# MLA key normalisation reworked: per-head key RMS computed as a broadcast row by a ones-matmul and a 512-wide row_rsqrt, replacing column sums, column rsqrt and diagonal-matmul broadcast

A Trainium2 kernel in Tile, reviewed for correctness before it was run.

## The reference

~~~python
import jax, jax.numpy as jnp
from jax import lax
import numpy as np
D_MODEL = 2048
BATCH = 1
SEQ = 256
DEPTH = 2
D_MIX = D_MODEL
GROUP = D_MIX // 4
MLA_HEADS = 4
MLA_NOPE = 128
MLA_ROPE = 64
MLA_V = GROUP // MLA_HEADS
MLA_QK = MLA_NOPE + MLA_ROPE
Q_LORA = 512
KV_LORA = 256
ROPE_BASE = 10000.0
ATT_BLOCK = 128
SC_WIDTH = GROUP
SC_K = 3
CF_WIDTH = GROUP
CF_K = 31
RET_HEADS = 4
RET_DV = GROUP // RET_HEADS
RET_DK = RET_DV // 2
RET_CHUNK = 128
D_FF = 5632
FFN_K = 3
PLE_DIM = 256
EPS = 1e-6
IN_SIZES = (Q_LORA, KV_LORA, MLA_ROPE,
            SC_WIDTH, SC_WIDTH, SC_WIDTH,
            CF_WIDTH, CF_WIDTH,
            RET_HEADS * RET_DK, RET_HEADS * RET_DK,
            RET_HEADS * RET_DV, RET_HEADS * RET_DV)
N_IN = sum(IN_SIZES)
kernel_name = "hybrid_parallel_mixer_block"
F32 = jnp.float32
def split_cols(z, sizes):
    idx = np.cumsum(np.array(sizes))[:-1].tolist()
    return jnp.split(z, idx, axis=-1)
def rmsnorm(x, g):
    xf = x.astype(F32)
    y = xf * lax.rsqrt(jnp.mean(xf * xf, axis=-1, keepdims=True) + EPS)
    return (y * g.astype(F32)).astype(x.dtype)
def layernorm(x, g, b):
    xf = x.astype(F32)
    mu = jnp.mean(xf, axis=-1, keepdims=True)
    xc = xf - mu
    y = xc * lax.rsqrt(jnp.mean(xc * xc, axis=-1, keepdims=True) + EPS)
    return (y * g.astype(F32) + b.astype(F32)).astype(x.dtype)
def causal_dwconv(x, w, b=None):
    K, C = w.shape
    y = lax.conv_general_dilated(x, w[:, None, :].astype(x.dtype), window_strides=(1,),
                                 padding=[(K - 1, 0)], dimension_numbers=('NWC', 'WIO', 'NWC'),
                                 feature_group_count=C)
    if b is not None:
        y = y + b.astype(y.dtype)
    return y
def rotate(x, pos, inv_freq):
    ang = pos.astype(F32)[:, :, None] * inv_freq[None, None, :]
    cos = jnp.cos(ang)[:, :, None, :]
    sin = jnp.sin(ang)[:, :, None, :]
    x1, x2 = jnp.split(x.astype(F32), 2, axis=-1)
    return jnp.concatenate([x1 * cos - x2 * sin, x2 * cos + x1 * sin], axis=-1).astype(x.dtype)
def causal_attention_blocked(q, k, v):
    B, S, H, Dq = q.shape
    Dv = v.shape[-1]
    nb = S // ATT_BLOCK
    scale = Dq ** -0.5
    qb = q.reshape(B, nb, ATT_BLOCK, H, Dq).transpose(1, 0, 2, 3, 4)
    k_idx = jnp.arange(S)
    def one_block(args):
        blk, qblk = args
        q_idx = blk * ATT_BLOCK + jnp.arange(ATT_BLOCK)
        s = jnp.einsum('bqhd,bkhd->bhqk', qblk, k, preferred_element_type=F32) * scale
        s = jnp.where(k_idx[None, :] <= q_idx[:, None], s, jnp.finfo(F32).min)
        pr = jax.nn.softmax(s, axis=-1)
        return jnp.einsum('bhqk,bkhd->bqhd', pr.astype(v.dtype), v)
    out = lax.map(one_block, (jnp.arange(nb), qb))
    return out.transpose(1, 0, 2, 3, 4).reshape(B, S, H, Dv)
def retention_chunkwise(q, k, v):
    B, S, H, dk = q.shape
    dv = v.shape[-1]
    C = RET_CHUNK
    n = S // C
    to_chunks = lambda t: t.astype(F32).reshape(B, n, C, H, t.shape[-1]).transpose(1, 0, 3, 2, 4)
    qc, kc, vc = to_chunks(q), to_chunks(k), to_chunks(v)
    lg = jnp.log(1.0 - 2.0 ** (-5.0 - jnp.arange(H, dtype=F32)))[:, None]
    idx = jnp.arange(C, dtype=F32)
    rel = idx[:, None] - idx[None, :]
    inner_decay = jnp.where(rel[None] >= 0, jnp.exp(lg[:, :, None] * rel[None]), 0.0)
    q_decay = jnp.exp(lg * (idx + 1.0))[None, :, :, None]
    k_decay = jnp.exp(lg * (C - 1.0 - idx))[None, :, :, None]
    chunk_decay = jnp.exp(lg[:, 0] * C)[None, :, None, None]
    def step(state, inp):
        qb, kb, vb = inp
        sc = jnp.einsum('bhqd,bhkd->bhqk', qb, kb) * inner_decay[None]
        inner = jnp.einsum('bhqk,bhkv->bhqv', sc, vb)
        cross = jnp.einsum('bhqd,bhdv->bhqv', qb, state) * q_decay
        new_state = state * chunk_decay + jnp.einsum('bhkd,bhkv->bhdv', kb * k_decay, vb)
        return new_state, inner + cross
    state0 = jnp.zeros((B, H, dk, dv), F32)
    _, out = lax.scan(step, state0, (qc, kc, vc))
    return out.transpose(1, 0, 3, 2, 4).reshape(B, S, H, dv)
def mla_group(zq, zkv, zkr, pos, g_qa, g_kva, w_q_up, w_kv_up, g_qn, g_kn):
    B, S, _ = zq.shape
    c_q = rmsnorm(zq, g_qa)
    c_kv = rmsnorm(zkv, g_kva)
    q = (c_q @ w_q_up).reshape(B, S, MLA_HEADS, MLA_QK)
    kv = (c_kv @ w_kv_up).reshape(B, S, MLA_HEADS, MLA_NOPE + MLA_V)
    k_nope, v = kv[..., :MLA_NOPE], kv[..., MLA_NOPE:]
    k_rope = jnp.broadcast_to(zkr[:, :, None, :], (B, S, MLA_HEADS, MLA_ROPE))
    k = jnp.concatenate([k_nope, k_rope], axis=-1)
    q = rmsnorm(q, g_qn)
    k = rmsnorm(k, g_kn)
    inv = ROPE_BASE ** (-jnp.arange(0, MLA_ROPE, 2, dtype=F32) / MLA_ROPE)
    q = jnp.concatenate([q[..., :MLA_NOPE], rotate(q[..., MLA_NOPE:], pos, inv)], axis=-1)
    k = jnp.concatenate([k[..., :MLA_NOPE], rotate(k[..., MLA_NOPE:], pos, inv)], axis=-1)
    o = causal_attention_blocked(q, k, v)
    return o.reshape(B, S, MLA_HEADS * MLA_V)
def retention_group(rq, rk, rv, rg, pos, g_ret):
    B, S, _ = rq.shape
    inv = 1.0 / (10000.0 ** jnp.linspace(0.0, 1.0, RET_DK // 2, dtype=F32))
    q = rotate(rq.reshape(B, S, RET_HEADS, RET_DK), pos, inv)
    k = rotate(rk.reshape(B, S, RET_HEADS, RET_DK), pos, inv) * (RET_DK ** -0.5)
    v = rv.reshape(B, S, RET_HEADS, RET_DV)
    o = retention_chunkwise(q, k, v)
    o = rmsnorm(o, g_ret).astype(rv.dtype)
    return jax.nn.silu(rg) * o.reshape(B, S, RET_HEADS * RET_DV)
def setup_inputs(seed: int = 0) -> dict:
    key = jax.random.key(seed)
    ks = jax.random.split(key, 32)
    L = DEPTH
    def w(i, shape, fan_in):
        return jax.random.normal(ks[i], shape, F32) * (fan_in ** -0.5)
    def gain(i, shape):
        return 1.0 + 0.02 * jax.random.normal(ks[i], shape, F32)
    def bias(i, shape):
        return 0.02 * jax.random.normal(ks[i], shape, F32)
    x = jax.random.normal(ks[0], (BATCH, SEQ, D_MODEL), F32)
    p = jax.random.normal(ks[1], (DEPTH, BATCH, SEQ, PLE_DIM), F32)
    offset = jax.random.randint(ks[2], (BATCH, 1), 0, 1024, dtype=jnp.int32)
    positions = jnp.arange(SEQ, dtype=jnp.int32)[None, :] + offset
    return {
        "x": x, "p": p, "positions": positions,
        "g_mix": gain(3, (L, D_MODEL)),
        "w_in": w(4, (L, D_MODEL, N_IN), D_MODEL),
        "g_qa": gain(5, (L, Q_LORA)),
        "g_kva": gain(6, (L, KV_LORA)),
        "w_q_up": w(7, (L, Q_LORA, MLA_HEADS * MLA_QK), Q_LORA),
        "w_kv_up": w(8, (L, KV_LORA, MLA_HEADS * (MLA_NOPE + MLA_V)), KV_LORA),
        "g_qn": gain(9, (L, MLA_QK)),
        "g_kn": gain(10, (L, MLA_QK)),
        "w_sc": w(11, (L, SC_K, SC_WIDTH), SC_K),
        "w_cf": w(12, (L, CF_K, CF_WIDTH), CF_K),
        "b_cf": bias(13, (L, CF_WIDTH)),
        "g_cf_ln": gain(14, (L, CF_WIDTH)),
        "b_cf_ln": bias(15, (L, CF_WIDTH)),
        "g_ret": gain(16, (L, RET_HEADS, RET_DV)),
        "w_o": w(17, (L, D_MIX, D_MODEL), D_MIX),
        "g_ffn": gain(18, (L, D_MODEL)),
        "w_up": w(19, (L, D_MODEL, 2 * D_FF), D_MODEL),
        "w_ffn_conv": w(20, (L, FFN_K, 2 * D_FF), FFN_K),
        "w_down": w(21, (L, D_FF, D_MODEL), D_FF),
        "g_pe": gain(22, (L, D_MODEL)),
        "w_pe": w(23, (L, PLE_DIM, D_MODEL), PLE_DIM),
        "w_pg": w(24, (L, D_MODEL, D_MODEL), D_MODEL),
    }
def reference(x, p, positions, g_mix, w_in, g_qa, g_kva, w_q_up, w_kv_up, g_qn, g_kn,
              w_sc, w_cf, b_cf, g_cf_ln, b_cf_ln, g_ret, w_o, g_ffn, w_up, w_ffn_conv,
              w_down, g_pe, w_pe, w_pg):
    for i in range(DEPTH):
        h = rmsnorm(x, g_mix[i])
        z = h @ w_in[i]
        (zq, zkv, zkr, sc_b, sc_c, sc_h, cf_a, cf_g, rq, rk, rv, rg) = split_cols(z, IN_SIZES)
        y_a = mla_group(zq, zkv, zkr, positions, g_qa[i], g_kva[i], w_q_up[i], w_kv_up[i],
                        g_qn[i], g_kn[i])
        y_b = sc_b * causal_dwconv(sc_c * sc_h, w_sc[i])
        u = causal_dwconv(cf_a * jax.nn.sigmoid(cf_g), w_cf[i], b_cf[i])
        y_c = jax.nn.silu(layernorm(u, g_cf_ln[i], b_cf_ln[i]))
        y_d = retention_group(rq, rk, rv, rg, positions, g_ret[i])
        y = jnp.concatenate([y_a, y_b, y_c, y_d], axis=-1) @ w_o[i]
        x = x + y
        uf = causal_dwconv(rmsnorm(x, g_ffn[i]) @ w_up[i], w_ffn_conv[i])
        gate, up = jnp.split(uf, 2, axis=-1)
        x = x + (jax.nn.silu(gate) * up) @ w_down[i]
        pe_gate = jax.nn.sigmoid(rmsnorm(x, g_pe[i]) @ w_pg[i])
        x = x + (p[i] @ w_pe[i]) * pe_gate
    return x
_drawn_inputs = setup_inputs
def setup_inputs(seed=0):
    import zlib
    import numpy as np
    out = dict(_drawn_inputs(seed))
    spreads = {}
    factors = {'g_qa': 8.0,
     'g_kva': 8.0,
     'g_qn': 8.0,
     'g_kn': 8.0,
     'b_cf': 3.418,
     'g_cf_ln': 6.663,
     'b_cf_ln': 7.727,
     'g_ret': 7.77,
     'g_ffn': 3.207,
     'g_pe': 134.795}
    for name, (base, spread) in spreads.items():
        noise = np.random.default_rng([zlib.crc32(name.encode()), seed]).standard_normal(out[name].shape)
        drawn = base * np.exp(spread * noise) if base else spread * noise
        out[name] = __import__('jax').numpy.asarray(drawn.astype(out[name].dtype))
    for name, factor in factors.items():
        out[name] = (out[name] * factor).astype(out[name].dtype)
    return out
~~~

## The kernel before

This version passed the check below.

Parts that the change does not touch are left out, as marked.

~~~python
from collections import deque
from contextlib import ExitStack
import numpy as np
import concourse.bass as bass
import concourse.tile as tile
from concourse import mybir
from concourse._compat import with_exitstack
F32 = mybir.dt.float32
F32R = mybir.dt.float32r
I32 = mybir.dt.int32
AF = mybir.ActivationFunctionType
ALU = mybir.AluOpType
AX = mybir.AxisListType
P = 128
D = 2048
S = 256
L = 2
KD = D // P
DFF = 5632
NFF = DFF // P
EPS = 1e-6
NIN = 4928
O_ZQ, O_ZKV, O_ZKR = 0, 512, 768
O_SB, O_SC, O_SH = 832, 1344, 1856
O_CA, O_CG = 2368, 2880
O_RQ, O_RK, O_RV, O_RG = 3392, 3648, 3904, 4416
CB = 16
CF_RATE = 0.4
HB = 8
GRP = 32
NHI, NLO = 3, 5
# ... lines 32 to 69 left out
YORD = list(range(0, 4)) + list(range(12, 16))
YLAST = list(range(4, 12))
# ... lines 72 to 101 left out
VC, NV = vec_plan()
NBLK = 0
class Paced:
    def __init__(self, tc, eng, state):
        self.tc, self.eng, self.state, self.anchor = tc, eng, state, None
    def __getattr__(self, name):
        fn = getattr(self.eng, name)
        def call(*a, **k):
            r = fn(*a, **k)
            if self.state["bg"] and self.anchor is not None:
                self.tc.add_manual_dep(
# ... lines 113 to 117 left out
class Bg:
# ... lines 119 to 125 left out
    def _step(self, q):
        self.state["bg"] = True
        try:
            while q:
# ... lines 130 to 150 left out
def trunk(ctx: ExitStack, tc: tile.TileContext, ws, xT, pT, pos, vec, dec, ident_d, rope_c, out):
    nc = tc.nc
    A, G = nc.scalar, nc.gpsimd
    state = {"bg": False}
    V, T = Paced(tc, nc.vector, state), Paced(tc, nc.tensor, state)
    nblk = ws.shape[0] * CB
    nhalf = nblk // HB
    one = ctx.enter_context(tc.tile_pool(name="one", bufs=1))
    wp = ctx.enter_context(tc.tile_pool(name="wp", bufs=1))
    tp = ctx.enter_context(tc.tile_pool(name="tp", bufs=1))
    pacc = ctx.enter_context(tc.tile_pool(name="pacc", bufs=2, space=bass.MemoryType.PSUM))
    pmis = ctx.enter_context(tc.tile_pool(name="pmis", bufs=4, space=bass.MemoryType.PSUM))
# ... lines 163 to 166 left out
    def tl(tag, shape, dt=F32, bufs=1, pool=None):
        return (pool or tp).tile(shape, dt, tag=tag, name=nm(tag), bufs=bufs)
    def pst():
        return pmis.tile([P, 512], F32, tag="ps", name=nm("ps"))
    ones = one.tile([P, P], F32, tag="ones", name="ones")
    V.memset(ones, 1.0)
    vt = one.tile([P, L * NV], F32, tag="vt", name="vt")
    nc.sync.dma_start(vt[:, 0:KD], vec[:, 0:KD])
    st = {"dma": 3, "hi": 0, "lo": 0, "b": 0, "uh": 0, "ul": 0}
    raws, his, los = {}, {}, {}
    NRAW = 3
    x = [one.tile([P, 2, S], F32, tag="x%d" % i, name="x%d" % i) for i in range(8)]
# ... lines 179 to 194 left out
    ident = one.tile([P, P], F32, tag="ident", name="ident")
    nc.sync.dma_start(ident, ident_d)
    ropec = one.tile([P, 5], F32, tag="ropec", name="ropec")
    nc.sync.dma_start(ropec, rope_c)
    nc.sync.dma_start(vt[:, KD:], vec[:, KD:])
    tabs = {}
    for nme in ("cm", "sm", "cr", "sr"):
        tabs[nme] = one.tile([P, S], F32, tag="tab" + nme, name="tab" + nme)
    posi = tabs["sr"].bitcast(I32)
    nc.sync.dma_start(posi, pos.broadcast_to([P, S]))
    dect = one.tile([P, 4, S], F32, tag="dect", name="dect")
    ones_r = one.tile([P, P], F32R, tag="ones_r", name="ones_r")
    A.copy(ones_r, ones)
    cfpad = []
    for i in range(4):
        c = one.tile([P, 30 + S], F32, tag="cfpad%d" % i, name="cfpad%d" % i)
# ... lines 211 to 213 left out
    for i in range(2):
        c = one.tile([P, 2 + S], F32, tag="scpad%d" % i, name="scpad%d" % i)
        G.memset(c[:, 0:2], 0.0)
        scpad.append(c)
    def warm(n):
        for _ in range(n):
            wm = pst()
            T.matmul(wm[:, 0:P], ones, ones, start=True, stop=True)
    warm(12)
    def vcol(layer, name, i):
# ... lines 224 to 232 left out
    def conv_hi(h):
        h = min(h, nhalf - 1)
        while st["hi"] <= h:
            i = st["hi"]
            while st["dma"] <= min(i // 2 + 1, ws.shape[0] - 1):
                c = st["dma"]
                raws[c] = tl("raw", [P, CB * P], F32, NRAW, wp)
# ... lines 240 to 244 left out
            for o in pieces(i):
                A.copy(his[i][:, o], src(i)[:, o])
            st["hi"] += 1
    def conv_lo(h):
# ... lines 249 to 273 left out
    def linear(xs, nmt, ab, ps=None, pre=None):
        K = len(xs)
        if ps is None:
            t = pacc.tile([P, 2, 512], F32, tag="acc", name=nm("acc"))
# ... lines 278 to 283 left out
        for k0 in range(0, K, step):
            ks = range(k0, min(k0 + step, K))
            if pre is not None:
                pre(k0)
            w = [(k, m, take()) for k in ks for m in range(nmt)]
            if not ab:
                for k, m, b in w:
                    f, l, xk = k == 0, k == K - 1, xs[k]
                    hi, lo = use("hi", b), use("lo", b)
                    T.matmul(ps[m][:, 0:S], hi, xk[:, 0:S], start=f, stop=False)
                    T.matmul(ps[m][:, 0:S], hi, xk[:, S:2 * S], start=False, stop=False)
                    T.anchor = T.matmul(ps[m][:, 0:S], lo, xk[:, 0:S], start=False, stop=l).ins
                bg.tick()
                continue
            seq = [("hi", k, m, b) for k, m, b in w]
            end = nmt if ks[-1] == K - 1 else 0
            seq[len(seq) - end:len(seq) - end] = [("lo", k, m, b) for k, m, b in w]
            for kind, k, m, b in seq:
                wt = use(kind, b)
                if kind == "hi":
                    T.anchor = T.matmul(ps[m], wt, xs[k], start=k == 0, stop=k == K - 1).ins
                else:
                    T.anchor = T.matmul(ps[m][:, S:2 * S], wt, xs[k][:, 0:S], start=False, stop=False).ins
                n += 1
                if n % (2 * nmt) == 0:
                    bg.tick()
        return t
    def linear_nat(xs):
        K = len(xs)
        t = pacc.tile([P, 2, 512], F32, tag="acc", name=nm("acc"))
        for k in range(K):
            b = take(4)
            hi, lo = use("hi", b, 4), use("lo", b, 4)
            f, l = k == 0, k == K - 1
            for tt in range(2):
                xh = xs[k][:, tt * P:(tt + 1) * P]
                xl = xs[k][:, S + tt * P:S + (tt + 1) * P]
                T.matmul(t[:, tt, :], xh, hi, start=f, stop=False)
                T.matmul(t[:, tt, :], xh, lo, start=False, stop=False)
                T.anchor = T.matmul(t[:, tt, :], xl, hi, start=False, stop=l).ins
            bg.tick()
        return t
    def bc(row, n):
        return row[:, None, :].broadcast_to([P, n, S])
    def evac(t, nmt, ab, out_, r=None):
        a = t[:, 0:nmt, 0:S]
        if ab:
            A.copy(out_, t[:, 0:nmt, S:2 * S])
            V.tensor_tensor(out_, a, out_, op=ALU.add)
            if r is not None:
                V.tensor_tensor(out_, out_, bc(r, nmt), op=ALU.mult)
        elif r is not None:
            V.tensor_tensor(out_, a, bc(r, nmt), op=ALU.mult)
        else:
            A.copy(out_, a)
        return out_
    def split(dst, src):
        A.copy(dst[:, 0:S], src)
        V.tensor_tensor(dst[:, S:2 * S], src, dst[:, 0:S].bitcast(F32), op=ALU.subtract)
    def split_g(dst, src, g):
        A.activation(dst[:, 0:S], src, AF.Identity, scale=g)
        V.scalar_tensor_tensor(dst[:, S:2 * S], src, g, dst[:, 0:S].bitcast(F32),
                               op0=ALU.mult, op1=ALU.subtract)
    def sm(n):
        return tl("s8", [P, n], F32, 24)
    def col_sums(ps, c0, srcs):
        for tt in range(2):
            for i, s in enumerate(srcs):
                s, one_ = s if isinstance(s, tuple) else (s, ones[0:s.shape[0], 0:1])
                T.matmul(ps[:, c0 + tt:c0 + tt + 1], s[:, tt * P:(tt + 1) * P], one_,
                         start=i == 0, stop=i == len(srcs) - 1)
    def rsqrt_col(v, n):
        y, t = sm(n), sm(n)
        V.tensor_scalar(y.bitcast(I32), v.bitcast(I32), 1, None, op0=ALU.arith_shift_right)
        V.tensor_scalar(y.bitcast(I32), y.bitcast(I32), -1.0, 1597463007.0, op0=ALU.mult, op1=ALU.add)
        for _ in range(3):
            V.tensor_tensor(t, y, y, op=ALU.mult)
            V.scalar_tensor_tensor(t, t, -0.5, v, op0=ALU.mult, op1=ALU.mult)
            V.scalar_tensor_tensor(y, t, 1.5, y, op0=ALU.add, op1=ALU.mult)
        return y
    def row_rsqrt(sq, y, v, t, cnt_):
        ps = pst()
        T.matmul(ps[:, 0:S], ones, sq, start=True, stop=True)
        yield
        V.tensor_scalar(v, ps[:, 0:S], 1.0 / cnt_, EPS, op0=ALU.mult, op1=ALU.add)
        V.tensor_scalar(y.bitcast(I32), v.bitcast(I32), 1, None, op0=ALU.arith_shift_right)
        V.tensor_scalar(y.bitcast(I32), y.bitcast(I32), -1.0, 1597463007.0, op0=ALU.mult, op1=ALU.add)
        for _ in range(3):
            V.tensor_tensor(t, y, y, op=ALU.mult)
            V.scalar_tensor_tensor(t, t, -0.5, v, op0=ALU.mult, op1=ALU.mult)
            yield
            V.scalar_tensor_tensor(y, t, 1.5, y, op0=ALU.add, op1=ALU.mult)
            yield
    def mean_eps(ps, n, cnt_):
        v = sm(n)
        V.tensor_scalar(v, ps[:, 0:n], 1.0 / cnt_, EPS, op0=ALU.mult, op1=ALU.add)
        return v
    def col_split(col, n):
        h, l = tl("s8r", [P, n], F32R, 6), tl("s8r", [P, n], F32R, 6)
        V.tensor_copy(h, col)
        V.tensor_tensor(l, col, h.bitcast(F32), op=ALU.subtract)
        return h.bitcast(F32), l.bitcast(F32)
    def row_gen(hl, c0=0):
        dg = row_diag(hl, c0)
        yield from wait_ticks(8)
        ps = pst()
        row_mm(ps[:, 0:S], dg)
        return ps[:, 0:S]
    def row_diag(hl, c0):
        dg = tl("dg", [P, 2, 2, P], F32R, 2)
        for i in range(2):
            for tt in range(2):
                A.activation(dg[:, i, tt], ident, AF.Identity, scale=hl[i][:, c0 + tt:c0 + tt + 1])
        return dg
    def row_mm(ps, dg):
        for i in range(2):
            T.matmul(ps, ones_r, dg[:, i], start=i == 0, stop=i == 1)
    def wait_ticks(n):
        for _ in range(n):
            yield
    def rope_tables():
        fq = one.tile([P, 2], F32, tag="fq", name="fq")
        V.tensor_copy(fq[0:64, 0:1], ropec[0:64, 0:1])
        V.tensor_copy(fq[64:P, 0:1], ropec[64:P, 1:2])
        V.tensor_scalar(fq[:, 1:2], ropec[:, 2:3], float(np.pi / 4), float(np.pi / 4), op0=ALU.mult, op1=ALU.add)
        ang, r, y = (slot(1, i, [P, S]) for i in (12, 13, 14))
        V.tensor_copy(ang, posi)
        yield
        V.tensor_scalar(ang, ang, fq[:, 0:1], None, op0=ALU.mult)
        V.tensor_scalar(y, ang, float(1 / (2 * np.pi)), 12582912.0, op0=ALU.mult, op1=ALU.add)
        yield
        V.tensor_scalar(y, y, 12582912.0, None, op0=ALU.subtract)
        V.scalar_tensor_tensor(r, y, -6.25, ang, op0=ALU.mult, op1=ALU.add)
        yield
        V.scalar_tensor_tensor(r, y, -17 / 512, r, op0=ALU.mult, op1=ALU.add)
        V.scalar_tensor_tensor(r, y, -(2 * np.pi - 6.25 - 17 / 512), r, op0=ALU.mult, op1=ALU.add)
        yield
        V.tensor_scalar(r, r, fq[:, 1:2], None, op0=ALU.add)
        V.tensor_scalar(y, r, float(np.pi), -2 * np.pi, op0=ALU.is_gt, op1=ALU.mult)
        yield
        V.tensor_tensor(ang, r, y, op=ALU.add)
        V.tensor_scalar(y, r, -float(np.pi), 2 * np.pi, op0=ALU.is_lt, op1=ALU.mult)
        yield
        V.tensor_tensor(r, ang, y, op=ALU.add)
        V.tensor_scalar(r, r, 3.1415925, -3.1415925, op0=ALU.min, op1=ALU.max)
        yield
        A.activation(r, r, AF.Sin)
        yield
        for i, nme in enumerate(("sm", "cm", "sr", "cr")):
            for q in range(4):
                G.dma_start(tabs[nme][32 * q:32 * q + 32], r[32 * i:32 * i + 32])
        yield from wait_ticks(3)
        for nme in ("sm", "sr"):
            V.tensor_scalar(tabs[nme], tabs[nme], ropec[:, 2:3], None, op0=ALU.mult)
            yield
    def rope(dst, src, n, ct, sn, tag):
        sw = tl(tag, [P, n, S], F32, 3)
        for q in range(4):
            A.copy(sw[32 * q:32 * q + 32], src[32 * (q ^ 1):32 * (q ^ 1) + 32])
        V.tensor_tensor(sw, sw, bc(sn, n), op=ALU.mult)
        if isinstance(dst, list):
            V.tensor_tensor(src, src, bc(ct, n), op=ALU.mult)
            for q, d in enumerate(dst):
                r = slice(64 * q, 64 * q + 64)
                G.memset(d[64 - 64 * q:128 - 64 * q], 0.0)
                V.tensor_tensor(d[r], src[r], sw[r], op=ALU.add)
        else:
            V.tensor_tensor(dst, src, bc(ct, n), op=ALU.mult)
            V.tensor_tensor(dst, dst, sw, op=ALU.add)
    class Norm:
        pass
    def norm_begin(layer, gname, sset):
        n = Norm()
        n.layer, n.g, n.xs, n.acc = layer, gname, sset, tl("nacc", [P, 2, S], F32, 2)
        n.done = 0
        return n
    def norm_square(n, i):
        if n.done == 0:
            A.activation(n.acc, x[i], AF.Square)
        else:
            sq = tl("c", [P, 2, S], F32, 2)
            A.activation(sq, x[i], AF.Square)
            V.tensor_tensor(n.acc, n.acc, sq, op=ALU.add)
        n.done += 1
    def norm_split(n, i):
        for m in range(2):
            split_g(n.xs[2 * i + m], x[i][:, m], vcol(n.layer, n.g, 2 * i + m))
    def norm_pair(n, i):
        norm_square(n, i)
        norm_split(n, i)
    def norm_end(n):
        V.tensor_tensor(n.acc[:, 0], n.acc[:, 0], n.acc[:, 1], op=ALU.add)
        yield from wait_ticks(7)
        if n.g != "g_mix":
            n.row = tl("rrow", [P, S], F32, 2)
            c = tl("c", [P, 2, S], F32, 2)
            yield from row_rsqrt(n.acc[:, 0], n.row, c[:, 0], c[:, 1], D)
            return
        ps = pst()
        col_sums(ps, 0, [n.acc[:, 0]])
        yield
        n.col = rsqrt_col(mean_eps(ps, 2, D), 2)
        rp = yield from row_gen(col_split(n.col, 2))
        n.row = tl("rrow", [P, S], F32, 2)
        A.copy(n.row, rp)
    def tiles(which, n):
        return [tl("S%d_%d" % (which, i), [P, 512], F32R) for i in range(n)]
    def slot(which, i, shape):
        return tl("S%d_%d" % (which, i), shape, F32)
    def layer_fwd(li, nrm, a, nxt):
        b = 1 - a
        h = nrm.xs
        ys = [None] * 16
        st_ = {}
        def evac_in(t, n, ab, tag="e", bufs=3):
            o = tl(tag, [P, n, S], F32, bufs)
            return evac(t, n, ab, o, nrm.row)
        def t_zkv(z):
            sq = tl("m", [P, 2, S], F32, 3)
            A.activation(sq, z, AF.Square)
            V.tensor_tensor(sq[:, 0], sq[:, 0], sq[:, 1], op=ALU.add)
            yield from wait_ticks(6)
            ps = pst()
            col_sums(ps, 0, [sq[:, 0]])
            yield
            rk = rsqrt_col(mean_eps(ps, 2, 256), 2)
            yield
            rp = yield from row_gen(col_split(rk, 2))
            st_["ckv"] = [tl("S2_%d" % (4 + i), [P, 512], F32R) for i in range(2)]
            c = tl("m", [P, 2, S], F32, 3)
            for i in range(2):
                V.scalar_tensor_tensor(c[:, i], z[:, i], vcol(li, "g_kva", i), rp, op0=ALU.mult, op1=ALU.mult)
            yield
            for i in range(2):
                split(st_["ckv"][i], c[:, i])
                yield
        def t_zkr(z):
            sq = tl("krsq", [P, S], F32)
            A.activation(sq, z[:, 0], AF.Square)
            st_["krsq"] = sq
            kg = tl("m", [P, 1, S], F32, 3)
            A.activation(kg, z, AF.Identity, scale=vcol(li, "g_kn", 1))
            yield
            kr = tl("kr", [P, 2, S], F32)
            rope([kr[:, q:q + 1] for q in range(2)], kg, 1, tabs["cm"], tabs["sm"], "m")
            st_["kr"] = kr
            yield
        def t_zq(z, j):
            if j == 0:
                st_["cq"] = [tl("S2_%d" % i, [P, 512], F32R) for i in range(4)]
                st_["zqsq"] = tl("nacc", [P, 2, S], F32, 2)
                A.activation(st_["zqsq"], z, AF.Square)
            else:
                sq = tl("m", [P, 2, S], F32, 3)
                A.activation(sq, z, AF.Square)
                V.tensor_tensor(st_["zqsq"], st_["zqsq"], sq, op=ALU.add)
            yield
            for i in range(2):
                split_g(st_["cq"][2 * j + i], z[:, i], vcol(li, "g_qa", 2 * j + i))
                yield
            if j == 1:
                V.tensor_tensor(st_["zqsq"][:, 0], st_["zqsq"][:, 0], st_["zqsq"][:, 1], op=ALU.add)
                yield from wait_ticks(4)
                ps = pst()
                col_sums(ps, 0, [st_["zqsq"][:, 0]])
                yield
                st_["ra"] = rsqrt_col(mean_eps(ps, 2, 512), 2)
                yield
        def do_up():
            bg.flush("A")
            ab = False
            ksq = []
            kn, qn = [], []
            for j in range(2):
                t = linear(st_["ckv"], 2, ab)
                sq = slot(b, j, [P, 2, S])
                A.activation(sq, t[:, :, 0:S], AF.Square)
                ksq.append(sq)
                kg = slot(b, 4 + j, [P, 2, S])
                A.activation(kg, t[:, :, 0:S], AF.Identity, scale=vcol(li, "g_kn", 0))
                kn.append(kg)
            t = linear_nat(st_["ckv"])
            vv = []
            for tt in range(2):
                v_ = slot(b, 6 + tt, [P, 512])
                A.copy(v_, t[:, tt])
                vv.append(v_)
            qsq = []
            for j in range(2):
                t = linear(st_["cq"], 2, ab)
                sq = slot(b, 8 + j, [P, 2, S])
                A.activation(sq, t[:, :, 0:S], AF.Square)
                qg = slot(b, 10 + j, [P, 2, S])
                A.activation(qg, t[:, :, 0:S], AF.Identity, scale=vcol(li, "g_qn", 0))
                qsq.append(sq)
                qn.append(qg)
            t = linear(st_["cq"], 2, ab)
            sq = slot(b, 2, [P, 2, S])
            A.activation(sq, t[:, :, 0:S], AF.Square)
            qg = slot(b, 3, [P, 2, S])
            A.activation(qg, t[:, :, 0:S], AF.Identity, scale=vcol(li, "g_qn", 1))
            bg.add("A", 1, t_attn(ksq, qsq, sq, kn, vv, qn, qg))
        def t_attn(ksq, qsq, qrsq, kn, vv, qn, qg):
            qr = slot(2, 5, [P, 2, S])
            rope(qr, qg, 2, tabs["cm"], tabs["sm"], "m")
            yield
            psk, psq = pst(), pst()
            col_sums(psk, 8, [(st_["krsq"], ropec[:, 3:4])])
            for hh in range(4):
                col_sums(psk, 2 * hh, [ksq[hh // 2][:, hh % 2]])
                col_sums(psq, 2 * hh, [qsq[hh // 2][:, hh % 2]])
            for j in range(2):
                for tt in range(2):
                    c = 8 + 4 * j + 2 * tt
                    T.matmul(psq[:, c:c + 2], qrsq[:, j, tt * P:(tt + 1) * P], ropec[:, 3:5], start=True, stop=True)
            yield
            ht = lambda t: t.rearrange("p (h t) -> p h t", t=2)
            bt = lambda t: t[:, None, :].broadcast_to([P, 4, 2])
            k2, v = sm(2), sm(8)
            V.tensor_copy(k2, psk[:, 8:10])
            V.tensor_tensor(ht(v), ht(psk[:, 0:8]), bt(k2), op=ALU.add)
            V.tensor_scalar(v, v, 1.0 / 192, EPS, op0=ALU.mult, op1=ALU.add)
            rkhl = col_split(rsqrt_col(v, 8), 8)
            yield
            ra = st_["ra"]
            q8, v = sm(8), sm(8)
            V.tensor_copy(q8, psq[:, 8:16])
            jst = lambda t: t.rearrange("p (j s t) -> p j s t", s=2, t=2)
            V.tensor_tensor(jst(v), jst(psq[:, 0:8]), q8.rearrange("p (j t s) -> p j s t", t=2, s=2), op=ALU.add)
            ra2 = sm(2)
            V.tensor_tensor(ra2, ra, ra, op=ALU.mult)
            V.scalar_tensor_tensor(ht(v), ht(v), 1.0 / 192, bt(ra2), op0=ALU.mult, op1=ALU.mult)
            V.tensor_scalar(v, v, EPS, None, op0=ALU.add)
            rq = rsqrt_col(v, 8)
            sc = sm(8)
            V.scalar_tensor_tensor(ht(sc), ht(rq), 192.0 ** -0.5, bt(ra), op0=ALU.mult, op1=ALU.mult)
            yield
            kr = st_["kr"]
            parts = ((0, 0, P), (1, P, S))
            for j in range(2):
                ps = pst()
                dgs = [row_diag(rkhl, 4 * j + 2 * s) for s in range(2)]
                yield from wait_ticks(8)
                for s in range(2):
                    row_mm(ps[:, s * S:(s + 1) * S], dgs[s])
                rks = slot(b, 9, [P, 2, S])
                A.copy(rks, ps.rearrange("p (s t) -> p s t", s=2))
                pq = [pst(), pst()]
                for s in range(2):
                    for qt, c0, n in parts:
                        qs = slice(qt * P, (qt + 1) * P)
                        T.matmul(pq[s][:, c0:c0 + n], qn[j][:, s, qs], kn[j][:, s, 0:n], start=True, stop=False)
                        T.matmul(pq[s][:, c0:c0 + n], qr[:, j, qs], kr[:, s, 0:n], start=False, stop=True)
                yield
                pp = []
                for s in range(2):
                    hh = 2 * j + s
                    sc_ = tl("m", [P, 384], F32, 3)
                    pp.append(sc_)
                    V.tensor_tensor(sc_[:, 0:P], pq[s][:, 0:P], rks[:, s, 0:P], op=ALU.mult)
                    V.tensor_tensor(sc_[:, P:384], pq[s][:, P:384], rks[:, s], op=ALU.mult)
                    for c0 in (0, S):
                        G.affine_select(out=sc_[:, c0:c0 + P], in_=sc_[:, c0:c0 + P], compare_op=ALU.is_ge,
                                        fill=-1e30, base=0, pattern=[[-1, P]], channel_multiplier=1)
                    yield
                    mx, nb, se, ri = sm(2), sm(2), sm(2), sm(2)
                    V.tensor_reduce(mx[:, 0:1], sc_[:, 0:P], axis=AX.X, op=ALU.max)
                    V.tensor_reduce(mx[:, 1:2], sc_[:, P:384], axis=AX.X, op=ALU.max)
                    V.scalar_tensor_tensor(nb, mx, -1.0, sc[:, 2 * hh:2 * hh + 2], op0=ALU.mult, op1=ALU.mult)
                    yield
                    for qt, c0, n in parts:
                        A.activation(sc_[:, c0:c0 + n], sc_[:, c0:c0 + n], AF.Exp, bias=nb[:, qt:qt + 1],
                                     scale=sc[:, 2 * hh + qt:2 * hh + qt + 1], accum_out=se[:, qt:qt + 1])
                    yield
                    V.reciprocal(ri, se)
                    for qt, c0, n in parts:
                        V.tensor_scalar(sc_[:, c0:c0 + n], sc_[:, c0:c0 + n], ri[:, qt:qt + 1], None, op0=ALU.mult)
                    yield
                yield from wait_ticks(4)
                pt_ = [pst(), pst()]
                for s in range(2):
                    for c in range(3):
                        T.transpose(pt_[s][:, c * P:(c + 1) * P], pp[s][:, c * P:(c + 1) * P], ident)
                for s in range(2):
                    A.copy(pp[s], pt_[s][:, 0:384])
                yield from wait_ticks(4)
                po = pst()
                for s in range(2):
                    hs = slice((2 * j + s) * P, (2 * j + s + 1) * P)
                    T.matmul(po[:, s * S:(s + 1) * S], vv[0][:, hs], pp[s][:, 0:S], start=True, stop=False)
                    T.matmul(po[:, s * S + P:(s + 1) * S], vv[1][:, hs], pp[s][:, S:384], start=False, stop=True)
                yield
                for s in range(2):
                    hh = 2 * j + s
                    ys[hh] = tl("S%d_%d" % (b, hh), [P, 512], F32R)
                    split(ys[hh], po[:, s * S:(s + 1) * S])
                    yield
        cfu = [None, None]
        def t_glu(z, i):
            sg = tl("c", [P, S], F32, 2)
            A.activation(sg, z[:, 1], AF.Sigmoid)
            V.tensor_tensor(cfpad[i][:, 30:], z[:, 0], sg, op=ALU.mult)
            yield
        def t_cf(i):
            if i % 2 == 0:
                cfu[i // 2] = tl("cfu%d" % (i // 2), [P, 2, S], F32)
            o = cfu[i // 2][:, i % 2]
            A.activation(o, cfpad[i][:, 30:], AF.Identity, scale=vcol(li, "w_cf", i * 31 + 30),
                         bias=vcol(li, "b_cf", i))
            for t in range(30):
                V.scalar_tensor_tensor(o, cfpad[i][:, t:t + S], vcol(li, "w_cf", i * 31 + t), o,
                                       op0=ALU.mult, op1=ALU.add)
                yield
        def t_ln():
            s2 = tl("c", [P, 2, S], F32, 2)
            V.tensor_tensor(s2, cfu[0], cfu[1], op=ALU.add)
            V.tensor_tensor(s2[:, 0], s2[:, 0], s2[:, 1], op=ALU.add)
            yield
            ps = pst()
            T.matmul(ps[:, 0:S], ones, s2[:, 0], start=True, stop=True)
            yield
            for j in range(2):
                V.scalar_tensor_tensor(cfu[j], bc(ps[:, 0:S], 2), -1.0 / 512, cfu[j], op0=ALU.mult, op1=ALU.add)
            yield
            q0, q1 = tl("c", [P, 2, S], F32, 2), tl("c", [P, 2, S], F32, 2)
            A.activation(q0, cfu[0], AF.Square)
            A.activation(q1, cfu[1], AF.Square)
            V.tensor_tensor(q0, q0, q1, op=ALU.add)
            V.tensor_tensor(q0[:, 0], q0[:, 0], q0[:, 1], op=ALU.add)
            yield
            rp = q0[:, 1]
            yield from row_rsqrt(q0[:, 0], rp, q1[:, 0], q1[:, 1], 512)
            for j in range(2):
                V.tensor_tensor(cfu[j], cfu[j], bc(rp, 2), op=ALU.mult)
            yield
            for i in range(4):
# ... lines 720 to 724 left out
        def t_rot(z, key, sl):
            st_[key] = slot(b, sl, [P, 2, S]) if key == "rk" else [slot(b, i, [P, 2, S]) for i in sl]
            rope(st_[key], z, 2, tabs["cr"], tabs["sr"], "m")
            yield
        def t_ret():
            rq, rk, v0, v1 = st_["rq"], st_["rk"], st_["rv0"], st_["rv1"]
            srg = [st_["rg0"], st_["rg1"]]
            os_ = [slot(2, 2 + j, [P, 2, S]) for j in range(2)]
            ss = tl("ss8", [P, 16], F32)
            for hh in range(4):
                j, s = hh // 2, hh % 2
                ps = pst()
                T.matmul(ps[:, 0:S], rk[:, j, 0:P], rq[s][:, j, :], start=True, stop=True)
                T.matmul(ps[:, S:384], rk[:, j, P:S], rq[s][:, j, P:S], start=True, stop=True)
                yield
                sd = tl("m", [P, 384], F32, 3)
                V.tensor_tensor(sd[:, 0:S], ps[:, 0:S], dect[:, hh], op=ALU.mult)
                V.tensor_tensor(sd[:, S:384], ps[:, S:384], dect[:, hh, 0:P], op=ALU.mult)
                yield from wait_ticks(2)
                po = pst()
                hs = slice(hh * P, (hh + 1) * P)
                T.matmul(po[:, 0:P], sd[:, 0:P], v0[:, hs], start=True, stop=True)
                T.matmul(po[:, P:S], sd[:, P:S], v0[:, hs], start=True, stop=False)
                T.matmul(po[:, P:S], sd[:, S:384], v1[:, hs], start=False, stop=True)
                yield
                A.copy(os_[j][:, s], po[:, 0:S])
                sq = tl("m", [P, S], F32, 3)
                for tt in range(2):
                    A.activation(sq[:, tt * P:(tt + 1) * P], po[:, tt * P:(tt + 1) * P], AF.Square,
                                 accum_out=ss[:, 2 * hh + tt:2 * hh + tt + 1])
                yield from wait_ticks(2)
            rr = ss[:, 8:16]
            V.tensor_copy(rr, rsqrt_col(mean_eps(ss, 8, P), 8))
            yield
            for hh in range(4):
                j, s = hh // 2, hh % 2
                o = os_[j][:, s]
                for tt in range(2):
                    A.activation(o[:, tt * P:(tt + 1) * P], o[:, tt * P:(tt + 1) * P], AF.Identity,
                                 scale=rr[:, 2 * hh + tt:2 * hh + tt + 1])
                yield from wait_ticks(4)
                pt_ = pst()
                for tt in range(2):
                    T.transpose(pt_[:, tt * P:(tt + 1) * P], o[:, tt * P:(tt + 1) * P], ident)
                yield
                y = tl("m", [P, S], F32, 3)
                V.scalar_tensor_tensor(y, pt_[:, 0:S], vcol(li, "g_ret", hh), srg[j][:, s],
                                       op0=ALU.mult, op1=ALU.mult)
                yield
                ys[12 + hh] = tl("S%d_%d" % (b, 12 + hh), [P, 512], F32R)
                split(ys[12 + hh], y)
                yield
        scv = {}
        def t_sc(z, i):
            pd = scpad[i % 2]
            V.tensor_tensor(pd[:, 2:], z[:, 0], z[:, 1], op=ALU.mult)
            if i % 2 == 0:
                scv[i // 2] = slot(2, 4, [P, 2, S])
            o = scv[i // 2][:, i % 2]
            A.activation(o, pd[:, 2:], AF.Identity, scale=vcol(li, "w_sc", 3 * i + 2))
# ... lines 785 to 797 left out
        AB_IN = True
        for kind, cols in in_groups():
# ... lines 800 to 802 left out
            if kind == "rv":
                t = linear_nat(h)
                for tt in range(2):
                    v_ = slot(b, 14 + tt, [P, 512])
                    A.activation(v_, t[:, tt], AF.Identity, scale=nrm.col[:, tt:tt + 1])
                    st_["rv%d" % tt] = v_
                continue
            n = len(cols)
            if kind == "cf01":
# ... lines 812 to 820 left out
                t = pacc.tile([P, 2, 512], F32, tag="acc", name=nm("acc"))
                t2 = [pst(), pst()]
                linear(h, 4, AB_IN, ps=[t[:, 0, :], t[:, 1, :]] + t2, pre=pre)
                if li == 0:
# ... lines 825 to 839 left out
            if kind in ("rg0", "rg1"):
                z = evac_in(t, n, AB_IN)
                g_ = slot(2, int(kind[2]), [P, 2, S])
                A.activation(g_, z, AF.Silu)
                st_[kind] = g_
                if kind == "rg1":
                    bg.add("R", 1, t_ret())
# ... lines 847 to 870 left out
        AB = True
        def x_add(t, i, ab=AB):
            if ab:
                e = tl("e", [P, 2, S], F32, 3)
                A.copy(e, t[:, :, S:2 * S])
                V.tensor_tensor(x[i], x[i], t[:, :, 0:S], op=ALU.add)
                V.tensor_tensor(x[i], x[i], e, op=ALU.add)
# ... lines 878 to 925 left out
        for i in range(8):
            pe = [pst(), pst()]
            linear(pt, 2, False, pe)
            parts = [(0, 2)] if i < 7 else [(0, 1), (1, 2)]
# ... lines 930 to 952 left out
def _host(inputs):
    f = lambda k: np.asarray(inputs[k])
    x, p, pos = f("x"), f("p"), f("positions")
    W = {k: f(k) for k in ("w_in", "w_kv_up", "w_q_up", "w_o", "w_up", "w_down", "w_pg", "w_pe")}
# ... lines 957 to 974 left out
    def put(name, li, arr):
        a = np.asarray(arr).reshape(-1, P).T
        vec[:, li, VC[name]:VC[name] + a.shape[1]] = a
    for li in range(L):
        for name in ("g_mix", "g_qa", "g_kva", "b_cf", "g_cf_ln", "b_cf_ln", "g_ret", "g_ffn", "g_pe",
# ... lines 980 to 984 left out
        for name in ("w_sc", "w_cf"):
            w = f(name)[li]
            put(name, li, w.reshape(w.shape[0], 4, P).transpose(1, 0, 2))
    vec = vec.reshape(P, L * NV)
    k = np.arange(P)[:, None, None].astype(np.float64)
# ... lines 990 to 1001 left out
def kernel(**inputs):
    import concourse.bacc as _bacc
    from concourse.bass_utils import run_bass_kernel_spmd as _run
    arrays = _host(inputs)
    nc = _bacc.Bacc("TRN2", target_bir_lowering=False, num_devices=1)
    args = []
    for name, a in arrays.items():
        args.append(nc.dram_tensor(name, a.shape, mybir.dt.from_np(a.dtype), kind="ExternalInput").ap())
    out = nc.dram_tensor("out", (8, P, 2, S), F32, kind="ExternalOutput").ap()
# ... lines 1011 to 1016 left out
~~~

## The change

The change shortens the key-norm part of `t_attn`. The squared RoPE key is added to each head's squared nope key. One ones-matmul over two heads (512 columns) then gives the sum of squares already broadcast over all partitions, and the generalised `row_rsqrt` turns it into the row factor `rks`. This removes the `psk` column sums, `col_split`, the four diagonal tiles and the eight-tick wait for each head pair, and it reuses the `S{b}_j` slots as scratch.

~~~diff
--- before.py
+++ after.py
@@ -362,11 +362,12 @@
             V.scalar_tensor_tensor(y, t, 1.5, y, op0=ALU.add, op1=ALU.mult)
         return y
     def row_rsqrt(sq, y, v, t, cnt_):
         ps = pst()
-        T.matmul(ps[:, 0:S], ones, sq, start=True, stop=True)
+        n = sq.shape[-1]
+        T.matmul(ps[:, 0:n], ones, sq, start=True, stop=True)
         yield
-        V.tensor_scalar(v, ps[:, 0:S], 1.0 / cnt_, EPS, op0=ALU.mult, op1=ALU.add)
+        V.tensor_scalar(v, ps[:, 0:n], 1.0 / cnt_, EPS, op0=ALU.mult, op1=ALU.add)
         V.tensor_scalar(y.bitcast(I32), v.bitcast(I32), 1, None, op0=ALU.arith_shift_right)
         V.tensor_scalar(y.bitcast(I32), y.bitcast(I32), -1.0, 1597463007.0, op0=ALU.mult, op1=ALU.add)
         for _ in range(3):
             V.tensor_tensor(t, y, y, op=ALU.mult)
@@ -518,9 +519,10 @@
                 split(st_["ckv"][i], c[:, i])
                 yield
         def t_zkr(z):
             sq = tl("krsq", [P, S], F32)
-            A.activation(sq, z[:, 0], AF.Square)
+            A.activation(sq[0:64], z[0:64, 0], AF.Square)
+            G.memset(sq[64:P], 0.0)
             st_["krsq"] = sq
             kg = tl("m", [P, 1, S], F32, 3)
             A.activation(kg, z, AF.Identity, scale=vcol(li, "g_kn", 1))
             yield
@@ -586,26 +588,21 @@
         def t_attn(ksq, qsq, qrsq, kn, vv, qn, qg):
             qr = slot(2, 5, [P, 2, S])
             rope(qr, qg, 2, tabs["cm"], tabs["sm"], "m")
             yield
-            psk, psq = pst(), pst()
-            col_sums(psk, 8, [(st_["krsq"], ropec[:, 3:4])])
+            psq = pst()
             for hh in range(4):
-                col_sums(psk, 2 * hh, [ksq[hh // 2][:, hh % 2]])
                 col_sums(psq, 2 * hh, [qsq[hh // 2][:, hh % 2]])
+                yield
+            for j in range(2):
+                V.tensor_tensor(ksq[j], ksq[j], bc(st_["krsq"], 2), op=ALU.add)
             for j in range(2):
                 for tt in range(2):
                     c = 8 + 4 * j + 2 * tt
                     T.matmul(psq[:, c:c + 2], qrsq[:, j, tt * P:(tt + 1) * P], ropec[:, 3:5], start=True, stop=True)
             yield
             ht = lambda t: t.rearrange("p (h t) -> p h t", t=2)
             bt = lambda t: t[:, None, :].broadcast_to([P, 4, 2])
-            k2, v = sm(2), sm(8)
-            V.tensor_copy(k2, psk[:, 8:10])
-            V.tensor_tensor(ht(v), ht(psk[:, 0:8]), bt(k2), op=ALU.add)
-            V.tensor_scalar(v, v, 1.0 / 192, EPS, op0=ALU.mult, op1=ALU.add)
-            rkhl = col_split(rsqrt_col(v, 8), 8)
-            yield
             ra = st_["ra"]
             q8, v = sm(8), sm(8)
             V.tensor_copy(q8, psq[:, 8:16])
             jst = lambda t: t.rearrange("p (j s t) -> p j s t", s=2, t=2)
@@ -620,15 +617,12 @@
             yield
             kr = st_["kr"]
             parts = ((0, 0, P), (1, P, S))
             for j in range(2):
-                ps = pst()
-                dgs = [row_diag(rkhl, 4 * j + 2 * s) for s in range(2)]
-                yield from wait_ticks(8)
-                for s in range(2):
-                    row_mm(ps[:, s * S:(s + 1) * S], dgs[s])
-                rks = slot(b, 9, [P, 2, S])
-                A.copy(rks, ps.rearrange("p (s t) -> p s t", s=2))
+                rks = slot(b, 9, [P, 512])
+                v = slot(b, j, [P, 512])
+                yield from row_rsqrt(v, rks, v, tl("m", [P, 512], F32, 3), 192)
+                rks = rks.rearrange("p (s t) -> p s t", s=2)
                 pq = [pst(), pst()]
                 for s in range(2):
                     for qt, c0, n in parts:
                         qs = slice(qt * P, (qt + 1) * P)
~~~

## The check

The check is the build for the chip, then a run in the instruction-level simulator with its race detector on. The run must end, and the outputs must be finite and agree with the reference within bounds. The ways it can end:

A. it passes
B. a data race: two accesses to the same memory (SBUF, PSUM or DRAM) that nothing orders, a PSUM bank conflict among them
C. a semaphore race: a wait that different increments can meet, or an increment or clear that is not ordered with a wait and can change what the wait sees
D. deadlock or hang: instructions wait on each other for ever, whether the build finds the cycle, the simulator stops, or the run times out
E. NaN or inf turns up in an output or on the way
F. wrong values: finite, but they differ from the reference by more than the check allows
G. a read of memory that was never written or still holds another tile's data, or an access out of bounds
H. the build refuses the kernel: no space, an operand or instruction that the hardware rules do not allow, or a check of the builder such as low-precision accumulation
I. the chip stops the program with an error

## The review, before the run

**Least trusted place: `v = slot(b, j, [P, 512])`, passed as `row_rsqrt(v, rks, v, ...)`.**
- `slot` calls `tl`, which calls `tile(...)`, so each call makes a new tile under tag `S{b}_{j}` with `bufs=1`. It does not return a second handle to `ksq[j]`.
- The sums of squares are written through the old handle: `V.tensor_tensor(ksq[j], ksq[j], bc(st_["krsq"], 2), op=ALU.add)`. Nothing reads `ksq[j]` after that.
- The first access to the new `v` is a read, `T.matmul(ps[:, 0:n], ones, sq, ...)` with `sq = v`. Its first write is the following `V.tensor_scalar(v, ps[:, 0:n], ...)`.
- So the matmul reads a tile that no instruction has written. There is no RAW edge from the `ksq[j]` add to this matmul, because they are different tiles.
- At best the bytes still belong to the earlier tile `ksq[j]`. The simulator refuses such a read, and a check for reads before writes would stop it earlier. This already happens for layer 0 at j=0.

**Second fault in the same line, at j=1.**
- The j=0 trip ends by writing `ys[0]` and `ys[1]` into `tl("S%d_%d" % (b, hh), ...)`, which are tags `S{b}_0` and `S{b}_1`.
- First writes under `S{b}_1` therefore run `ksq[1]`, `ys[1]`, then `v` of j=1, with one buffer.
- `ys[1]` should stay live until the output projection has read it. That projection also needs `ys[2]` and `ys[3]`, which depend on `v` of j=1. This is a slot cycle that the build would report.
- It is reached only after the j=0 read, in trace order. If nothing in the builder objects to a tile whose first access is a read, this deadlock shows first.

**Checked and found safe:**
- `row_rsqrt` width: `n` is 256 for the old callers (`n.acc[:, 0]`, `q0[:, 0]`), so they are unchanged. For the new call, 512 fp32 fill one 2 KiB PSUM bank, which is the per-matmul limit on the Trainium skill's PSUM page.
- In-place use of `v` as both `sq` and `v`: by itself this is fine. The write follows the matmul, since it reads `ps`.
- `krsq`: `A.activation(sq[0:64], z[0:64, 0], AF.Square)` and `G.memset(sq[64:P], 0.0)` cover all 128 partitions. They replace the mask column `ropec[:, 3:4]`. GpSimd touches SBUF only.
- `bc(st_["krsq"], 2)` is `[P, 2, S]`, matching `ksq[j]`.
- Formula as intended: 128 nope squares plus 64 RoPE squares, times 1/192, plus EPS, then three Newton steps. The reference normalises before it rotates, and `krsq` is squared before the rotation; `rks` is one factor per key and head and RoPE is linear, so scaling the scores by `rks` afterwards matches the reference.
- `psq`: each column sum is a single matmul with start and stop, into separate columns. No accumulation group is left open across the new `yield`s. One bank fewer is held, since `psk` is gone.
- `rks`: slot `S{b}_9` held `qsq[1]`, whose last reader is `col_sums(psq, ...)`. The j=1 `rks` waits for the j=0 score multiplies. The rearranged view `p s t` fits its uses `rks[:, s, 0:P]` and `rks[:, s]`.
- Tag `m`, three buffers: the temporary `[P, 512]` is the same size as `[P, 2, S]`. It is dead before `pp` takes two buffers, so peak use does not grow.
- Removing `rkhl` leaves no dangling use in the shown code. `row_diag` and `row_mm` are still used by `row_gen`.

Silent wrong values are unlikely. They would need an unchecked read that lands on the old bytes and a build that survives j=1.

Chances: A 2%, B 2%, C 0%, D 38%, E 5%, F 2%, G 46%, H 5%, I 0%.

Forecast: G

## The result

The version deadlocked.

~~~text
DeadlockException: Deadlock detected!
Tile S1_1_280_1686 (needed by I-1701, InstTensorScalarPtr from kernel.py::110) is waiting for a slot of tag 'S1_1' of pool 'tp' (bufs=1); all of that tag's slots are held by S1_1_278_1676.
Tile hi_460_2825 (needed by I-2826, InstTensorCopy from kernel.py::246) is waiting for a slot of tag 'hi' of pool 'wp' (bufs=3); all of that tag's slots are held by hi_448_2736, hi_451_2751, hi_457_2811.
Tile S1_6_454_2804 (needed by I-2805, InstTensorCopy from kernel.py::341) is waiting for a slot of tag 'S1_6' of pool 'tp' (bufs=1); all of that tag's slots are held by S1_6_198_1199.
Tile S1_7_455_2807 (needed by I-2808, InstTensorCopy from kernel.py::341) is waiting for a slot of tag 'S1_7' of pool 'tp' (bufs=1); all of that tag's slots are held by S1_7_199_1201.
Tile raw_475_2928 (needed by I-2929, InstDMACopy from kernel.py::240) is waiting for a slot of tag 'raw' of pool 'wp' (bufs=3); all of that tag's slots are held by raw_450_2749, raw_459_2823, raw_466_2874.
If the tiles on a line above must be live at the same time, raise bufs= for their tag or give some of them another tag.
  line 1005, in kernel: with tile.TileContext(nc) as tc:
~~~

## The repair

A later version passed the same check. Against the failing version:

~~~diff
--- before.py
+++ after.py
@@ -613,19 +613,19 @@
             V.tensor_scalar(v, v, EPS, None, op0=ALU.add)
             rq = rsqrt_col(v, 8)
             sc = sm(8)
             V.scalar_tensor_tensor(ht(sc), ht(rq), 192.0 ** -0.5, bt(ra), op0=ALU.mult, op1=ALU.mult)
             yield
             kr = st_["kr"]
             parts = ((0, 0, P), (1, P, S))
             for j in range(2):
                 rks = slot(b, 9, [P, 512])
-                v = slot(b, j, [P, 512])
+                v = ksq[j].rearrange("p s t -> p (s t)")
                 yield from row_rsqrt(v, rks, v, tl("m", [P, 512], F32, 3), 192)
                 rks = rks.rearrange("p (s t) -> p s t", s=2)
                 pq = [pst(), pst()]
                 for s in range(2):
                     for qt, c0, n in parts:
                         qs = slice(qt * P, (qt + 1) * P)
                         T.matmul(pq[s][:, c0:c0 + n], qn[j][:, s, qs], kn[j][:, s, 0:n], start=True, stop=False)
                         T.matmul(pq[s][:, c0:c0 + n], qr[:, j, qs], kr[:, s, 0:n], start=False, stop=True)
                 yield
~~~

## Why

**The lines.** Inside `for j in range(2)` in `t_attn`, the change adds `v = slot(b, j, [P, 512])` and `yield from row_rsqrt(v, rks, v, ...)`. `slot` calls `tl`, which makes a new tile under tag `S{b}_{j}` with `bufs=1`. It does not return the old `ksq[j]`.

**First writes under tag `S1_1` in code order, with b = 1:**
1. `ksq[1]`, written by the Square activation in `do_up`. In this version its last access is the add `V.tensor_tensor(ksq[j], ksq[j], bc(st_["krsq"], 2), op=ALU.add)`, before the head-pair loop, so it releases normally.
2. `ys[1]`, made at the end of trip j=0 by `ys[hh] = tl("S%d_%d" % (b, hh), ...)` and written by `split`.
3. `v` of trip j=1. Its first access is the read in `T.matmul(ps[:, 0:n], ones, sq, ...)`. Its first write is `V.tensor_scalar(v, ps[:, 0:n], ...)`, and that is where it needs a slot.

**The cycle.** The holder, `ys[1]`, comes first in code, and the waiter, `v` of j=1, comes after it. `ys[1]` is an input of the output projection, which comes later than both. That projection also needs `ys[2]` and `ys[3]`. Trip j=1 makes those two from scores scaled by `rks`, and `rks` is computed from `v`. So `v` waits for `ys[1]` to be released, and that release waits for work that depends on `v`. The code of the projection is left out above; its inputs are inferred from the reference and from `YORD`.

**The message.**
- The waiter `S1_1_280` is needed by an `InstTensorScalarPtr` from line 110, the call inside `Paced`. So it is a Vector instruction, as the `tensor_scalar` is.
- The holder is `S1_1_278`. Name numbers 278, 279, 280 fit `ys[1]`, then `rks`, then `v`, which are consecutive `tl` calls in the code if no other task draws a name between them. The body of `nm` is left out.
- Line 341 counts out to the copy in `split`. The `S1_6` and `S1_7` holders fit `vv[0]` and `vv[1]`, made by `slot(b, 6 + tt, [P, 512])` and still needed by the `po` matmuls of j=1. Their waiters are later `split` outputs.
- The `hi` and `raw` lines are the weight stream backing up. These four lines read as consequences of the jam.
- There is no `S1_0` line. There `v` of j=0 is finished inside `row_rsqrt`, before `ys[0]` needs the slot.

**A second fault in the same line.** The sums are in `ksq[j]`, but the matmul reads the new `v`, which nothing has written. The build ended on the deadlock, so how that read would have been reported is not run.

**The repair.** One line changes: `v = ksq[j].rearrange("p s t -> p (s t)")`. No third tile is made under `S1_1` before the output projection, so the cycle is gone. The matmul now reads the tile that holds the sums. Overwriting it in place is sound, because the matmul is the last use of those sums. This cures both faults, and the repaired version passed.

After the repair, `ys[1]` is the waiter and `ksq[1]` the earlier holder. The holder's last use, the `row_rsqrt` of j=1, stands later in code than the waiter's first write. It does not depend on `ys[1]`, so there is no cycle.

The repair keeps the wider `row_rsqrt`, the zero-padded `krsq`, the add into `ksq`, the dropped `psk` and `row_diag` steps, and `rks` in slot 9. None of them had to change for the check to pass. Raising `bufs` for the tag, as the message offers, would leave the unwritten read in place (not run).

## On a chip

The deadlock is found at build time in Tile's slot allocation, so this version yields no program to run on a chip. The misdirected read in the same line would feed the matmul whatever bytes its address held, with no data dependency on the add into `ksq[j]`, because that add names another tile; this rests on the code alone and was not run.

## The review in hindsight

The review found the cause and described the deadlock correctly: "First writes under `S{b}_1` therefore run `ksq[1]`, `ys[1]`, then `v` of j=1, with one buffer", followed by the dependence on `ys[2]` and `ys[3]`. It then chose G, with D at 38%.

The step that went wrong is "It is reached only after the j=0 read, in trace order". That assumed the unwritten read would be refused while the code is traced, or in any case before slots are assigned. It ranked the two faults by trip number, when the stage that reports each one decides.

Refusing a read of bytes that belong to an earlier tile is the simulator's work. Slot deadlocks are found when the kernel is built. A tile takes its slot at its first write, and in this run the unwritten read did not stop the build before the slot deadlock was reported. The review wrote the right conditional itself: "If nothing in the builder objects to a tile whose first access is a read, this deadlock shows first." Following that branch would have given D.

## What to carry to other kernels

When a change reuses a tag as scratch, check whether the call makes a new tile or returns the old one. Data written through the old handle is not in the new tile.

For every tag with `bufs=1`, list the first writes in code order over all loop trips, outputs included. If a later tile's slot depends on releasing an earlier one whose reader needs that later tile's result, the build deadlocks. When one line carries several faults, rank them by the stage that reports them: build before simulation.
